# A change to a kernel

A Trainium2 kernel in Tile. Each change is traced through the code before it is run; then its result is given, and at the end why.

## The inputs

From the reference program:

~~~python
D_MODEL = 2048
BATCH = 1
SEQ = 512
DEPTH = 1
CHUNK = 64
N_MIXERS = 2
EPS = 1e-6
SSM_EXPAND = 2
D_INNER = SSM_EXPAND * D_MODEL
SSM_HEADDIM = 64
SSM_HEADS = D_INNER // SSM_HEADDIM
SSM_GROUPS = 8
SSM_HEADS_PER_GROUP = SSM_HEADS // SSM_GROUPS
SSM_STATE = 128
SSM_CONV = 4
SSD_CHUNK = CHUNK
CONV_DIM = D_INNER + 2 * SSM_GROUPS * SSM_STATE
SSM_IN = D_INNER + CONV_DIM + SSM_HEADS
DT_MIN = 1e-3
DT_MAX = 1e-1
POOL_EXPAND = 2
D_POOL = POOL_EXPAND * D_MODEL
POOL_WINDOWS = (2, 4, 8, 16)
POOL_GROUPS = len(POOL_WINDOWS)
POOL_GROUP_DIM = D_POOL // POOL_GROUPS
kernel_name = "hybrid_ssd_multiscale_pool_trunk"
_drawn_inputs = setup_inputs
def setup_inputs(seed: int = 0) -> dict:
    key = jax.random.key(seed)
    ks = jax.random.split(key, 20)
    n_a = (DEPTH + N_MIXERS - 1) // N_MIXERS
    n_b = DEPTH // N_MIXERS
    f32 = jnp.float32
    x = jax.random.normal(ks[0], (BATCH, SEQ, D_MODEL), f32)
    ln_g = 1.0 + 0.05 * jax.random.normal(ks[1], (DEPTH, D_MODEL), f32)
    final_g = 1.0 + 0.05 * jax.random.normal(ks[2], (D_MODEL,), f32)
    ssm_w_in = jax.random.normal(ks[3], (n_a, D_MODEL, SSM_IN), f32) * D_MODEL ** -0.5
    ssm_conv_w = jax.random.normal(ks[4], (n_a, SSM_CONV, CONV_DIM), f32) * SSM_CONV ** -0.5
    ssm_conv_b = 0.01 * jax.random.normal(ks[5], (n_a, CONV_DIM), f32)
    u_dt = jax.random.uniform(ks[6], (n_a, SSM_HEADS), f32)
    dt0 = jnp.exp(u_dt * (np.log(DT_MAX) - np.log(DT_MIN)) + np.log(DT_MIN))
    ssm_dt_bias = dt0 + jnp.log(-jnp.expm1(-dt0))
    ssm_a_log = jnp.log(jax.random.uniform(ks[7], (n_a, SSM_HEADS), f32, 1.0, 16.0))
    ssm_d = 1.0 + 0.1 * jax.random.normal(ks[8], (n_a, SSM_HEADS), f32)
    ssm_norm_g = 1.0 + 0.05 * jax.random.normal(ks[9], (n_a, D_INNER), f32)
    ssm_w_out = jax.random.normal(ks[10], (n_a, D_INNER, D_MODEL), f32) * D_INNER ** -0.5
    pool_w_in = jax.random.normal(ks[11], (n_b, D_MODEL, 2 * D_POOL), f32) * D_MODEL ** -0.5
    pool_w_group = jax.random.normal(ks[12], (n_b, POOL_GROUPS, POOL_GROUP_DIM, POOL_GROUP_DIM), f32) * POOL_GROUP_DIM ** -0.5
    pool_scale = 1.0 + 0.1 * jax.random.normal(ks[13], (n_b, D_POOL), f32)
    pool_w_out = jax.random.normal(ks[14], (n_b, D_POOL, D_MODEL), f32) * D_POOL ** -0.5
    return {"x": x, "ln_g": ln_g, "final_g": final_g,
            "ssm_w_in": ssm_w_in, "ssm_conv_w": ssm_conv_w, "ssm_conv_b": ssm_conv_b,
            "ssm_dt_bias": ssm_dt_bias, "ssm_a_log": ssm_a_log, "ssm_d": ssm_d,
            "ssm_norm_g": ssm_norm_g, "ssm_w_out": ssm_w_out,
            "pool_w_in": pool_w_in, "pool_w_group": pool_w_group,
            "pool_scale": pool_scale, "pool_w_out": pool_w_out}
def setup_inputs(seed=0):
    import zlib
    import numpy as np
    out = dict(_drawn_inputs(seed))
    spreads = {}
    factors = {'ssm_conv_b': 5.767}
    for name, (base, spread) in spreads.items():
        noise = np.random.default_rng([zlib.crc32(name.encode()), seed]).standard_normal(out[name].shape)
        drawn = base * np.exp(spread * noise) if base else spread * noise
        out[name] = __import__('jax').numpy.asarray(drawn.astype(out[name].dtype))
    for name, factor in factors.items():
        out[name] = (out[name] * factor).astype(out[name].dtype)
    return out
~~~

## The kernel

This version passes the check below. Lines that stand in the diff are not repeated here, as marked.

~~~python
from contextlib import ExitStack
import numpy as np
import concourse.bass as bass
import concourse.tile as tile
from concourse import mybir
from concourse._compat import with_exitstack
from concourse.masks import make_identity
F32 = mybir.dt.float32
# ... lines 9 to 15 stand in the diff
KT = DM // P
DI = 4096
G = 8
H = 64
HD = 64
NC = L // P
# ... lines 22 to 27 stand in the diff
    V, S, T, Q = nc.vector, nc.scalar, nc.tensor, nc.gpsimd
    sl = slice(None)
# ... lines 30 to 36 stand in the diff
    ps_mm = ctx.enter_context(psum("ps_mm", 2))
    ph1 = ExitStack()
# ... lines 39 to 48 stand in the diff
    V.memset(one, 1.0)
    S.activation(one, one, AF.Identity)
    par = const.tile([P, 48 * 5 + 2 * NU], F32, name="par")
    convw = par[:, 0:192].rearrange("p (t k) -> p t k", k=4)
    convb = par[:, 192:240]
    dskip = par[:, 240:240 + NU]
# ... lines 55 to 67 stand in the diff
    def rsqrt_small(dst, ssq, pool, n, width, tag, bufs=1):
        v = pool.tile([P, width], F32, name=f"{tag}_v", bufs=bufs)
        V.tensor_scalar(out=v, in0=ssq, scalar1=1.0 / n, scalar2=EPS, op0=ALU.mult, op1=ALU.add)
        r = pool.tile([P, width], F32, name=f"{tag}_r", bufs=bufs)
        S.activation(r, v, AF.Sqrt)
        V.reciprocal(r, r)
        t = pool.tile([P, width], F32, name=f"{tag}_t", bufs=bufs)
        V.tensor_tensor(out=t, in0=r, in1=r, op=ALU.mult)
        V.tensor_tensor(out=t, in0=t, in1=v, op=ALU.mult)
        V.tensor_scalar(out=t, in0=t, scalar1=-0.5, scalar2=1.5, op0=ALU.mult, op1=ALU.add)
        V.tensor_tensor(out=dst, in0=r, in1=t, op=ALU.mult)
# ... lines 79 to 117 stand in the diff
        return raw
# ... lines 119 to 137 stand in the diff
        elif k > 1:
# ... lines 139 to 155 stand in the diff
        V.tensor_tensor(out=lo[:, c, :], in0=raw[:, c, :], in1=hi[:, c, :], op=ALU.subtract)
    q0, q1 = slice(0, 4), slice(4, 8)
    for t in range(2):
        bc_raw(t, 0)
    bc_load(0, 0, q0)
    xraw[0] = load_x(0)
    bc_load(1, 0, q0)
    xraw[1] = load_x(1)
    bc_load(0, 0, q1)
    bc_load(1, 0, q1)
    xraw[2] = load_x(2)
    for k in range(KT):
        if k == 0:
            bc_split(0, 0, q0)
            split_x(0, xraw[0])
            bc_split(1, 0, q0)
        elif k % 2 == 0:
            split_x(k // 2, xraw[k // 2])
        if k % 2 == 0 and k:
            square_x(k // 2 - 1, xraw.pop(k // 2 - 1))
        if k == 2:
            for t in range(2):
                bc_split(t, 0, q1)
            xraw[3] = load_x(3)
        if k == 4:
            for t in range(2):
                bc_raw(t, 1)
                bc_load(t, 1, sl)
                if t == 0:
                    xraw[4] = load_x(4)
            xraw[5] = load_x(5)
        if k == 6:
            for t in range(2):
                bc_split(t, 1, q0)
            xraw[6] = load_x(6)
            xraw[7] = load_x(7)
        if k == 8:
            for t in range(2):
                bc_split(t, 1, q1)
        if k == 10:
            nc.sync.dma_start(par, d["par"])
            get_piece(4)
            nc.sync.dma_start(dab, d["dab"].partition_broadcast(P))
        if k == 12:
            get_piece(5)
# ... lines 201 to 212 stand in the diff
    ones = const.tile([P, P], F32, name="ones")
    Q.memset(ones, 1.0)
    Q.memset(xr[:, 0:3], 0.0)
    rtok = const.tile([P, NC], F32, name="rtok")
    rbc = const.tile([P, L], F32, name="rbc")
    def x_norm():
        pssq = ps_tr.tile([P, L], F32, name="tr")
        for c in range(NC):
            T.matmul(pssq[:, c:c + 1], sx[:, c * P:(c + 1) * P], ones[:, 0:1], start=True, stop=True)
        rsqrt_small(rtok, pssq[:, 0:NC], const, DM, NC, "rx")
        diag = sp.tile([P, NC, P], F32, name="z", bufs=2)
        for c in range(NC):
            V.tensor_scalar(out=diag[:, c, :], in0=ident, scalar1=rtok[:, c:c + 1], scalar2=None, op0=ALU.mult)
        def rest():
            prb = ps_tr.tile([P, L], F32, name="tr")
            for c in range(NC):
                T.matmul(prb[:, c * P:(c + 1) * P], ones, diag[:, c, :], start=True, stop=True)
            V.tensor_copy(out=rbc, in_=prb)
        return rest
    dt = const.tile([P, NC, H], F32, name="dt")
    cs = const.tile([P, NC, H], F32, name="cs")
    nwl = const.tile([P, NC, H], F32, name="nwl")
# ... lines 235 to 242 stand in the diff
            V.tensor_tensor(out=wa[i][:, :, H:P], in0=wd[:, c, :], in1=wa[i][:, :, 0:H], op=ALU.subtract)
        dts["w"] = wa
    def dt_mm():
# ... lines 246 to 253 stand in the diff
    def dt_softplus():
        pt = ps_tr.tile([P, NC, P], F32, name="tr")
        for c in range(NC):
            T.transpose(pt[:, c, :], dts["r"][:, c * P:(c + 1) * P], ident)
        t0 = sp.tile([P, NC, H], F32, name="z", bufs=2)
        t1 = sp.tile([P, NC, H], F32, name="y", bufs=2)
        t2 = sp.tile([P, NC, H], F32, name="z", bufs=2)
        V.tensor_tensor(out=t0, in0=pt[:, :, 0:H], in1=dtb.unsqueeze(1).to_broadcast([P, NC, H]), op=ALU.add)
        V.tensor_tensor(out=t0, in0=pt[:, :, H:P], in1=t0, op=ALU.add)
        V.scalar_tensor_tensor(out=t1, in0=t0, scalar=-1.0, in1=t0, op0=ALU.mult, op1=ALU.max)
        S.activation(t1, t1, AF.Exp, scale=-1.0)
        V.tensor_scalar(out=t2, in0=t1, scalar1=2.0, scalar2=None, op0=ALU.add)
        V.reciprocal(t2, t2)
        V.tensor_tensor(out=t1, in0=t1, in1=t2, op=ALU.mult)
        V.tensor_tensor(out=t2, in0=t1, in1=t1, op=ALU.mult)
        q = sp.tile([P, NC, H], F32, name="y", bufs=2)
        V.tensor_scalar(out=q, in0=t2, scalar1=1.0 / 17, scalar2=None, op0=ALU.mult)
        for n in (15, 13, 11, 9, 7, 5, 3):
            V.scalar_tensor_tensor(out=q, in0=q, scalar=1.0 / n, in1=t2, op0=ALU.add, op1=ALU.mult)
        V.scalar_tensor_tensor(out=q, in0=q, scalar=1.0, in1=t1, op0=ALU.add, op1=ALU.mult)
        V.tensor_scalar(out=t0, in0=t0, scalar1=0.0, scalar2=None, op0=ALU.max)
        V.scalar_tensor_tensor(out=dt, in0=q, scalar=2.0, in1=t0, op0=ALU.mult, op1=ALU.add)
        S.activation(expa, expa, AF.Exp)
        V.scalar_tensor_tensor(out=t1, in0=dt, scalar=-1.0, in1=expa.unsqueeze(1).to_broadcast([P, NC, H]),
                               op0=ALU.mult, op1=ALU.mult)
        dts["a"] = t1
    def dt_sums():
        pc = ps_tr.tile([P, NC, H], F32, name="tr")
        T.matmul(pc, tri, dts["a"], start=True, stop=True)
# ... lines 283 to 306 stand in the diff
            V.scalar_tensor_tensor(out=ca, in0=xr[:, k:k + L], scalar=convw[:, t, k:k + 1], in1=ca,
# ... lines 308 to 348 stand in the diff
            nc.sync.dma_start(ecs[hh * HD:hh * HD + HD, :], escr[2 * u + hh, :].partition_broadcast(HD))
# ... lines 350 to 474 stand in the diff
            V.scalar_tensor_tensor(out=lo[:, j, :], in0=yr[:, j, :], scalar=ng[:, kk:kk + 1],
                                   in1=h[:, j, :].bitcast(F32), op0=ALU.mult, op1=ALU.subtract)
        return h, lo
# ... lines 478 to 492 stand in the diff
    add(b0 + 3, dt_load)
    add(b0 + 10, norm_a)
    add(b0 + 16, norm_b)
    add(b0 + 16, dt_mm)
    add(b0 + 30, g_bt, 0)
    add(b0 + 26, dt_softplus)
# ... lines 499 to 505 stand in the diff
                get_piece(2 * n + k // 8 + 2)
            run(n * KT + k)
            if ps is None:
                ps = ps_mm.tile([P, L], F32, name="mm")
            mm_k(ps, pieces[2 * n + k // 8], k % 8, k)
            if k % 8 == 7:
                del pieces[2 * n + k // 8]
        if n == 2:
# ... lines 514 to 524 stand in the diff
        for k in range(n):
            (hi, lo), (yh, yl) = w[k // 2], ys[blk[k // 2]]
            hi, lo, yh, yl = hi[:, k % 2, :], lo[:, k % 2, :], yh[:, k % 2, tt], yl[:, k % 2, tt]
            T.matmul(ps, yh, hi, start=k == 0, stop=False)
            T.matmul(ps, yh, lo, start=False, stop=False)
            T.matmul(ps, yl, hi, start=False, stop=k == n - 1)
    def y_norm():
        pssq = ps_tr.tile([P, L], F32, name="tr")
        for c in range(NC):
            T.matmul(pssq[:, c:c + 1], sx[:, c * P:(c + 1) * P], ones[:, 0:1], start=True, stop=True)
        rsqrt_small(ry, pssq[:, 0:NC], const, DI, NC, "ry")
    ry = const.tile([P, NC], F32, name="ry")
    ps_o = ps_mm
    add(max(ev) + 8, y_norm)
    wlast = []
    def last_piece(i):
        raw = load_piece(wo_src(blocks[-1][i % 2], i // 2), OSH)
        hi = fp.tile(OSH, F32R, name=f"hi{i}") if i < 7 else op.tile(OSH, F32R, name="hi")
        lo = fp.tile(OSH, F32R, name=f"lo{i}") if i < 7 else op.tile(OSH, F32R, name="lo")
        S.copy(out=hi, in_=raw)
# ... lines 545 to 557 stand in the diff
                    ys[1] = load_y(1)
                if s == 2 and t % 2 == 0 and kb and len(blocks[kb + 1]) > t // 2:
                    p = blocks[kb + 1][t // 2]
                    ys[p] = load_y(p)
                for k in range(2 * nb):
                    run(step)
                    step += 1
                c = slice(s * L, (s + 1) * L)
                a = acc[t][:, c]
                if kb == 2 + t:
                    xt = fp.tile([P, L], F32, name="xt", bufs=3)
# ... lines 569 to 575 stand in the diff
                    V.tensor_tensor(out=a, in0=ps, in1=a, op=ALU.add)
# ... lines 577 to 591 stand in the diff
        xg = acc[t - 1] if t else fp.tile([P, DM], F32, name="xg")
        for s in range(4):
            ps = ps_o.tile([P, L], F32, name="mm")
            mm_o(ps, blocks[-1], wlast[2 * s:2 * s + 2], t)
            a = acc[t][:, s * L:(s + 1) * L]
            V.scalar_tensor_tensor(out=a, in0=ps, scalar=ry[:, t:t + 1], in1=a, op0=ALU.mult, op1=ALU.add)
            sq = fp.tile([P, L], F32, name="sq", bufs=2)
            S.activation(sq, a, AF.Square, accum_out=ss[:, s:s + 1])
            V.tensor_tensor(out=xg[:, s * L:(s + 1) * L], in0=a, in1=fg[:, s * L:(s + 1) * L], op=ALU.mult)
        s1 = fp.tile([P, 1], F32, name="s1", bufs=2)
        V.tensor_reduce(out=s1, in_=ss, axis=mybir.AxisListType.X, op=ALU.add)
        ro = fp.tile([P, 1], F32, name="ro", bufs=2)
        rsqrt_small(ro, s1, fp, DM, 1, "ro", 2)
        n = 2 if t < NC - 1 else 4
        for i in range(n):
            c = slice(i * (DM // n), (i + 1) * (DM // n))
            if i < n - 1:
                V.tensor_scalar(out=xg[:, c], in0=xg[:, c], scalar1=ro, scalar2=None, op0=ALU.mult)
            else:
                S.activation(xg[:, c], xg[:, c], AF.Identity, scale=ro)
            (nc.sync, nc.scalar)[i // (n - 1)].dma_start(out[t * P:(t + 1) * P, c], xg[:, c])
def layout(x, ln_g, final_g, w_in, conv_w, conv_b, dt_bias, a_log, dsk, norm_g, w_out):
    c = np.ascontiguousarray
    w = w_in[0]
    return {
        "x": c(x[0]),
        "xT": c(x[0].T.reshape(KT, P, L).transpose(1, 0, 2)),
        "lng": c(ln_g[0].reshape(KT, P).T),
        "fg": c(final_g),
        "wi": c(w[:, :10240].reshape(KT, P, 80, P).transpose(2, 1, 0, 3)),
        "wdt": c(w[:, 10240:].reshape(KT, P, H).transpose(1, 0, 2)),
        "par": c(np.concatenate([conv_w[0].reshape(4, 48, P).transpose(2, 1, 0).reshape(P, 192),
                                 conv_b[0].reshape(48, P).T, np.repeat(dsk[0], HD).reshape(NU, P).T,
                                 norm_g[0].reshape(NU, P).T], axis=1)),
        "dab": c(np.concatenate([dt_bias[0], a_log[0]])),
        "wo": c(w_out[0].reshape(G, 4, P, 4, L).transpose(0, 3, 2, 1, 4)),
    }
def kernel(x, ln_g, final_g, ssm_w_in, ssm_conv_w, ssm_conv_b, ssm_dt_bias, ssm_a_log, ssm_d,
           ssm_norm_g, ssm_w_out, **unused):
    import concourse.bacc as bacc
# ... lines 632 to 638 stand in the diff
    with tile.TileContext(nc) as tc:
        mamba_layer(tc, d, out)
    r = run_bass_kernel_spmd(nc, [{f"in_{n}": a for n, a in arrays.items()}], core_ids=[0])
    return r.results[0]["out"].reshape(1, L, DM)
~~~

## The check

Each version is built for the chip and then run in the instruction-level simulator with its race detector on. The run must end, and the outputs must be finite and agree with the reference within bounds. A version can fail by a data race, a semaphore race, a deadlock, NaN or inf, wrong values, a read of memory that it has not written, or a refusal by the build. The simulator fills memory that was never written with NaN and refuses most reads of bytes that still belong to an earlier tile. Tile gives a tile its slot at its first write; tiles of one tag take their slots in the order in which the code first writes them, while other ready work may be reordered; a deadlock over slots is found when the kernel is built. The race detector takes semaphore waits and drains, with what follows from them, as order. Queue order serves between TensorE's matmuls and transposes, except in the row-tile case below; on another engine it does not order a compute instruction's write after an earlier compute instruction's read, whatever the distance. It also counts as data races, when nothing orders them, two engines on one PSUM bank and 32-partition quadrant, reads included; two matmuls from different row tiles of one tiling mode into one bank and quadrant; and two Pool instructions in which different Q7 cores both read or both write the same 16 partitions, the cores being counted from each operand's start partition. A wait on an engine's compute instruction covers its earlier compute instructions. Most reads of SBUF or PSUM bytes last written under another tensor's name are refused, padding included.

## Change 1, to the kernel above

~~~diff
--- before.py
+++ after.py
@@ -9,7 +9,7 @@
 F32R = mybir.dt.float32r
 AF = mybir.ActivationFunctionType
 ALU = mybir.AluOpType
-MANUAL = {mybir.EngineType.PE, mybir.EngineType.SP}
+MANUAL = {mybir.EngineType.PE, mybir.EngineType.SP, mybir.EngineType.Pool}
 P = 128
 L = 512
 DM = 2048
@@ -22,6 +22,8 @@
 UPG = 4
 NU = G * UPG
 EPS = 1e-6
+KH = KT // 2
+LH = L // 2
 @with_exitstack
 def mamba_layer(ctx: ExitStack, tc: tile.TileContext, d: dict, out: bass.AP):
     nc = tc.nc
@@ -30,7 +32,6 @@
     ctx.enter_context(tc.manual_schedule(engines=MANUAL))
     const = ctx.enter_context(tc.tile_pool(name="const", bufs=1))
     wp = ctx.enter_context(tc.tile_pool(name="wp", bufs=3))
-    yp0 = ctx.enter_context(tc.tile_pool(name="yp0", bufs=1))
     dram = ctx.enter_context(tc.tile_pool(name="dram", bufs=1, space=bass.MemoryType.DRAM))
     def psum(name, bufs):
         return tc.tile_pool(name=name, bufs=bufs, space=bass.MemoryType.PSUM)
@@ -39,10 +40,10 @@
     sp = ph1.enter_context(tc.tile_pool(name="ssd", bufs=1))
     phx = ExitStack()
     xp = phx.enter_context(tc.tile_pool(name="xhat", bufs=1, side="right"))
+    ps_q = ph1.enter_context(psum("ps_q", 1))
     ps_tr = ph1.enter_context(psum("ps_tr", 2))
     ps_yd = ph1.enter_context(psum("ps_yd", 1))
     ps_yo = ph1.enter_context(psum("ps_yo", 1))
-    ps_st = ph1.enter_context(psum("ps_st", 1))
     lng = const.tile([P, KT], F32, name="lng")
     S.dma_start(lng, d["lng"])
     one = const.tile([P, 1], F32, name="one")
@@ -55,13 +56,13 @@
     ng = par[:, 240 + NU:240 + 2 * NU]
     dab = const.tile([P, 2 * H], F32, name="dab")
     dtb, expa = dab[:, 0:H], dab[:, H:2 * H]
-    def load_piece(src, shape):
-        raw = wp.tile(shape, F32, name="raw", bufs=2)
+    def load_piece(src, shape, name="ra"):
+        raw = wp.tile(shape, F32, name=name, bufs=1 if name == "rb" else 2)
         nc.sync.dma_start(raw, src)
         return raw
-    def split_piece(raw, shape, pool):
-        hi = pool.tile(shape, F32R, name="hi")
-        lo = pool.tile(shape, F32R, name="lo")
+    def split_piece(raw, shape, pool, names=("hi", "lo"), bufs=None):
+        hi = pool.tile(shape, F32R, name=names[0], bufs=bufs)
+        lo = pool.tile(shape, F32R, name=names[1], bufs=bufs)
         S.copy(out=hi, in_=raw)
         V.tensor_tensor(out=lo, in0=raw, in1=hi, op=ALU.subtract)
         return hi, lo
@@ -79,39 +80,45 @@
     yscr = [dram.tile([P, UPG, L], F32, name=f"yscr{g}") for g in range(G)]
     cscr = dram.tile([H, L], F32, name="cscr")
     escr = dram.tile([H, 2 * P], F32, name="escr")
-    seq = [("B", 0), ("C", 0)]
+    NPL = 8
+    seq = [(("B", 0), ("C", 0))]
     for u in range(NU):
         if u % UPG == 2 and u + 2 < NU:
-            seq += [("B", u // UPG + 1), ("C", u // UPG + 1)]
-        seq += [("x", u), ("z", u)]
+            seq.append((("B", u // UPG + 1), ("C", u // UPG + 1)))
+        seq.append((("x", u), ("z", u)))
+    plain = [s for pair in (seq[0], seq[1], seq[2], seq[3]) for s in pair]
+    quads = seq[NPL // 2:]
     tile_of = {"z": 0, "x": 32, "B": 64, "C": 72}
-    at = {s: i for i, s in enumerate(seq)}
+    QS = 28
+    at = {s: i * KT for i, s in enumerate(plain)}
+    for i, pair in enumerate(quads):
+        for s in pair:
+            at[s] = NPL * KT + i * QS
+    END = NPL * KT + len(quads) * QS
     WSH = [P, 8, P]
     OSH = [P, 2, L]
     blocks = [[0], [1]] + [[p, p + 1] for p in range(2, 16, 2)]
     wo_order = [(p, s) for blk in blocks[:-1] for s in range(4) for p in blk]
     def wo_src(p, s):
         return d["wo"][p // 2, s, :, p % 2 * 2:p % 2 * 2 + 2, :]
-    NP = 2 * len(seq)
     pieces = {}
-    def w_src(n):
-        kind, i = seq[n // 2]
-        return d["wi"][tile_of[kind] + i, :, (n % 2) * 8:(n % 2) * 8 + 8, :]
+    opieces = {}
+    rtag = ("ra", "ra", "rb", "rc")
+    def w_half(s, half):
+        kind, i = s
+        return d["wi"][tile_of[kind] + i, :, half * 8:half * 8 + 8, :]
     def get_piece(n):
-        if n in pieces or n >= NP + len(wo_order):
-            return
-        if n < NP:
-            pieces[n] = split_piece(load_piece(w_src(n), WSH), WSH, wp)
-        else:
-            p, s = wo_order[n - NP]
-            pieces[n] = split_piece(load_piece(wo_src(p, s), OSH), OSH, op if n % 4 == 3 else wp)
-    xh = [xp.tile([P, L], F32R, name=f"xh{k}") for k in range(KT)]
-    xl = [xp.tile([P, L], F32R, name=f"xl{k}") for k in range(KT)]
+        if n < 2 * NPL and n not in pieces:
+            pieces[n] = split_piece(load_piece(w_half(plain[n // 2], n % 2), WSH, rtag[n % 4]), WSH, wp)
+    def get_out(n, name="ra"):
+        if n < len(wo_order) and n not in opieces:
+            opieces[n] = split_piece(load_piece(wo_src(*wo_order[n]), OSH, name), OSH, op if n % 4 == 3 else wp)
+    xh = xp.tile([P, KT, L], F32R, name="xh")
+    xl = xp.tile([P, KT, L], F32R, name="xl")
+    SSH = [P, 4, LH]
     xr = sp.tile([P, L + 3], F32, name="xr")
-    xbuf = [("csb", 2), ("csb", 2), ("m", 2), ("msh", 1), ("msl", 1)]
     def load_x(k2):
-        name, bufs = xbuf[k2 % 5]
-        raw = sp.tile([P, 2, L], F32, name=name, bufs=bufs)
+        raw = xp.tile([P, 2, L], F32, name=f"s{k2}")
         n = 2 if k2 else 1
         for j in range(0, 2, n):
             nc.sync.dma_start(raw[:, j:j + n, :], d["xT"][:, 2 * k2 + j:2 * k2 + j + n, :])
@@ -119,19 +126,15 @@
     def split_x(k2, raw):
         for j in range(2):
             k = 2 * k2 + j
-            S.activation(xh[k], raw[:, j, :], AF.Identity, scale=lng[:, k:k + 1])
-            V.scalar_tensor_tensor(out=xl[k], in0=raw[:, j, :], scalar=lng[:, k:k + 1],
-                                   in1=xh[k].bitcast(F32), op0=ALU.mult, op1=ALU.subtract)
+            S.activation(xh[:, k, :], raw[:, j, :], AF.Identity, scale=lng[:, k:k + 1])
+            V.scalar_tensor_tensor(out=xl[:, k, :], in0=raw[:, j, :], scalar=lng[:, k:k + 1],
+                                   in1=xh[:, k, :].bitcast(F32), op0=ALU.mult, op1=ALU.subtract)
     sx = const.tile([P, L], F32, name="sx")
     sqs = []
-    sqbuf = [(n, 2) for n in ("xs", "bc", "y", "z", "csth", "cstl") for _ in range(2)] + \
-        [(n, 1) for n in ("bsl", "bsh")] + [("xd", 2), ("xdth", 2)]
     def square_x(k2, raw):
         for j in range(2):
-            name, bufs = sqbuf[2 * k2 + j]
-            sq = sp.tile([P, L], F32, name=name, bufs=bufs)
-            S.activation(sq, raw[:, j, :], AF.Square)
-            sqs.append(sq)
+            S.activation(raw[:, j, :], raw[:, j, :], AF.Square)
+            sqs.append(raw[:, j, :])
     def add_x(k):
         if k == 0:
             V.tensor_tensor(out=sx, in0=sqs[0], in1=sqs[1], op=ALU.add)
@@ -139,17 +142,17 @@
             V.tensor_tensor(out=sx, in0=sx, in1=sqs[k], op=ALU.add)
     def mm_k(ps, w, k8, k):
         hi, lo = w
-        T.matmul(ps, hi[:, k8, :], xh[k], start=k == 0, stop=False)
-        T.matmul(ps, hi[:, k8, :], xl[k], start=False, stop=False)
-        T.matmul(ps, lo[:, k8, :], xh[k], start=False, stop=k == KT - 1)
-    ps_bc = ps_yd.tile([P, 2, L], F32, name="yd")
+        T.matmul(ps, hi[:, k8, :], xh[:, k, :], start=k == 0, stop=False)
+        T.matmul(ps, hi[:, k8, :], xl[:, k, :], start=False, stop=False)
+        T.matmul(ps, lo[:, k8, :], xh[:, k, :], start=False, stop=k == KT - 1)
+    ps_bc = [ps_tr.tile([P, L], F32, name="tr"), ps_yd.tile([P, L], F32, name="yd")]
     w0, raws, xraw = {}, {}, {}
     def bc_raw(t, half):
-        raws[t, half] = wp.tile(WSH, F32, name="raw", bufs=2)
-        pool, a, b = (yp0, "yh", "yl") if t and half else (wp, "hi", "lo")
-        w0[t, half] = (pool.tile(WSH, F32R, name=a), pool.tile(WSH, F32R, name=b))
+        raws[t, half] = wp.tile(WSH, F32, name=rtag[2 * half + t], bufs=1 if half > t else 2)
+        names, bufs = (("h1h", "h1l"), 1) if t and half else (("hi", "lo"), None)
+        w0[t, half] = [wp.tile(WSH, F32R, name=n, bufs=bufs) for n in names]
     def bc_load(t, half, c):
-        nc.sync.dma_start(raws[t, half][:, c, :], w_src(2 * t + half)[:, c, :])
+        nc.sync.dma_start(raws[t, half][:, c, :], w_half(plain[t], half)[:, c, :])
     def bc_split(t, half, c):
         raw, (hi, lo) = raws[t, half], w0[t, half]
         S.copy(out=hi[:, c, :], in_=raw[:, c, :])
@@ -201,12 +204,12 @@
         if k == KT - 1:
             square_x(KT // 2 - 1, xraw.pop(KT // 2 - 1))
         for t in range(2):
-            mm_k(ps_bc[:, t, :], w0[t, k // 8], k % 8, k)
+            mm_k(ps_bc[t], w0[t, k // 8], k % 8, k)
     ident = const.tile([P, P], F32, name="ident")
     make_identity(nc, ident)
     mask = const.tile([P, 3, P], F32, name="mask")
     Q.memset(mask, 1.0)
-    for i in (0, 2):
+    for i in (0, 1):
         Q.affine_select(out=mask[:, i, :], in_=mask[:, i, :], compare_op=ALU.is_ge, fill=0.0, base=0,
                         pattern=[[1, P]], channel_multiplier=-1)
     tri = mask[:, 0, :]
@@ -235,8 +238,8 @@
     win = const.tile([P, 2, H], F32, name="win")
     dts = {}
     def dt_load():
-        wd = load_piece(d["wdt"], [P, KT, HD])
-        wa = [sp.tile([P, KT // 2, P], F32R, name=n) for n in ("msh", "msl")]
+        wd = load_piece(d["wdt"], [P, KT, HD], "rb")
+        wa = [sp.tile([P, KT // 2, P], F32R, name=n) for n in ("csb", "m")]
         for i in range(2):
             c = slice(i * 8, i * 8 + 8)
             S.copy(out=wa[i][:, :, 0:H], in_=wd[:, c, :])
@@ -246,8 +249,8 @@
         ps = ps_tr.tile([P, L], F32, name="tr")
         for k in range(KT):
             w = dts["w"][k // 8][:, k % 8, :]
-            T.matmul(ps, w, xh[k], start=k == 0, stop=False)
-            T.matmul(ps, w, xl[k], start=False, stop=k == KT - 1)
+            T.matmul(ps, w, xh[:, k, :], start=k == 0, stop=False)
+            T.matmul(ps, w, xl[:, k, :], start=False, stop=k == KT - 1)
         dr = sp.tile([P, L], F32, name="y", bufs=2)
         V.tensor_tensor(out=dr, in0=ps, in1=rbc, op=ALU.mult)
         dts["r"] = dr
@@ -283,24 +286,23 @@
         V.tensor_copy(out=cs, in_=pc)
         pl = ps_tr.tile([P, NC, H], F32, name="tr")
         T.matmul(pl, ones, dts["a"], start=True, stop=True)
-        V.tensor_tensor(out=nwl, in0=cs, in1=pl, op=ALU.subtract)
-        V.tensor_tensor(out=win[:, 0, :], in0=nwl[:, 0, :], in1=pl[:, 1, :], op=ALU.subtract)
+        V.tensor_tensor(out=nwl, in0=pl, in1=cs, op=ALU.subtract)
+        V.tensor_tensor(out=win[:, 0, :], in0=nwl[:, 0, :], in1=pl[:, 1, :], op=ALU.add)
         V.tensor_copy(out=win[:, 1, :], in_=nwl[:, 1, :])
-        S.activation(win, win, AF.Exp, scale=-1.0)
+        S.activation(win, win, AF.Exp)
     def dt_spread():
         pct = ps_tr.tile([H, NC, P], F32, name="tr")
         for c in range(NC):
             T.transpose(pct[:, c, :], cs[:, c, :], ident)
-        cst = sp.tile([H, NC, P], F32, name="xd", bufs=2)
+        cst = sp.tile([H, NC, P], F32, name="y", bufs=2)
         V.tensor_copy(out=cst, in_=pct)
         nc.sync.dma_start(cscr, cst.rearrange("h c l -> h (c l)"))
         ec = sp.tile([H, 2, P], F32, name="y", bufs=2)
         S.activation(ec[:, 0, :], cst[:, 2, :], AF.Exp)
         S.activation(ec[:, 1, :], cst[:, 3, :], AF.Exp, bias=cst[:, 2, P - 1:P])
         nc.sync.dma_start(escr, ec.rearrange("h c l -> h (c l)"))
-    def conv_silu(ps, t, name, bufs):
-        V.tensor_tensor(out=xr[:, 3:L + 3], in0=ps, in1=rbc, op=ALU.mult)
-        ca = sp.tile([P, L], F32, name=name, bufs=bufs)
+    def conv_silu(t, name):
+        ca = sp.tile([P, L], F32, name=name, bufs=2)
         V.tensor_scalar(out=ca, in0=xr[:, 3:L + 3], scalar1=convw[:, t, 3:4], scalar2=convb[:, t:t + 1],
                         op0=ALU.mult, op1=ALU.add)
         for k in range(3):
@@ -308,41 +310,41 @@
                                    op0=ALU.mult, op1=ALU.add)
         S.activation(ca, ca, AF.Silu)
         return ca
+    def normed(ps):
+        V.tensor_tensor(out=xr[:, 3:L + 3], in0=ps, in1=rbc, op=ALU.mult)
     def split(src, shape, name, bufs=1):
         hi = sp.tile(shape, F32R, name=name + "h", bufs=bufs)
         lo = sp.tile(shape, F32R, name=name + "l", bufs=bufs)
         S.copy(out=hi, in_=src)
         V.tensor_tensor(out=lo, in0=src, in1=hi, op=ALU.subtract)
         return hi, lo
-    def mm3(o, a, b, sa, sb):
-        T.matmul(o, a[0][sa], b[0][sb], start=True, stop=False)
-        T.matmul(o, a[0][sa], b[1][sb], start=False, stop=False)
-        T.matmul(o, a[1][sa], b[0][sb], start=False, stop=True)
     gr = [dict() for _ in range(G)]
     un = [dict() for _ in range(NU)]
-    def g_b(g, ps):
-        gr[g]["Bs"] = conv_silu(ps, 32 + g, "bc", 2)
-        gr[g]["B"] = split(gr[g]["Bs"], [P, L], "bs")
+    def g_b(g):
+        gr[g]["B"] = conv_silu(32 + g, "bc")
     def g_bt(g):
         pbt = ps_tr.tile([P, 2, P], F32, name="tr")
         for c in range(2):
-            T.transpose(pbt[:, c, :], gr[g]["Bs"][:, c * P:(c + 1) * P], ident)
-        gr[g]["Bt"] = split(pbt, [P, 2, P], "bt", 2)
-    def g_c(g, ps):
-        gr[g]["C"] = split(conv_silu(ps, 40 + g, "bc", 2), [P, L], "cst", 2)
+            T.transpose(pbt[:, c, :], gr[g]["B"][:, c * P:(c + 1) * P], ident)
+        Bt = sp.tile([P, 2, P], F32, name="bt", bufs=2)
+        S.copy(out=Bt, in_=pbt)
+        gr[g]["Bt"] = Bt
+    def g_c(g):
+        gr[g]["C"] = conv_silu(40 + g, "bc")
+        gr[g]["Cs"] = split(gr[g]["C"][:, LH:L], [P, LH], "cst", 2)
     def g_cb(g):
         cbm = sp.tile([P, 2, 3, P], F32, name="cbm")
+        B, C = gr[g]["B"], gr[g]["C"]
         for i in range(2):
             pcb = ps_tr.tile([P, 3, P], F32, name="tr")
             s0 = slice(i * 2 * P, i * 2 * P + P)
             s1 = slice(i * 2 * P + P, (i + 1) * 2 * P)
-            l2 = slice(i * 2 * P, (i + 1) * 2 * P)
-            mm3(pcb[:, 0:2, :], gr[g]["B"], gr[g]["C"], (sl, s0), (sl, l2))
-            mm3(pcb[:, 2, :], gr[g]["B"], gr[g]["C"], (sl, s1), (sl, s1))
+            T.matmul(pcb[:, 0::2, :], B[:, s0], C[:, i * 2 * P:(i + 1) * 2 * P], start=True, stop=True)
+            T.matmul(pcb[:, 1, :], B[:, s1], C[:, s1], start=True, stop=True)
             V.tensor_tensor(out=cbm[:, i], in0=pcb, in1=mask, op=ALU.mult)
         gr[g]["cbm"] = cbm
     def u_load(u):
-        csb = sp.tile([P, 2, L], F32, name="csb", bufs=2)
+        csb = sp.tile([P, 2, L], F32, name="csb")
         nc.sync.dma_start(csb, cscr[2 * u:2 * u + 2, :].partition_broadcast(P))
         ecs = sp.tile([P, 2 * P], F32, name="ecs", bufs=3)
         for hh in range(2):
@@ -350,125 +352,214 @@
         un[u]["csb"], un[u]["ecs"] = csb, ecs
     def u_decay(u):
         csb, h0, cbm = un[u]["csb"], 2 * u, gr[u // UPG]["cbm"]
-        m = sp.tile([P, 2, 6 * P], F32, name="m", bufs=2)
-        ma = m[:, :, 0:4 * P].rearrange("p c (h l) -> p c h l", h=2)
-        mb = m[:, :, 4 * P:6 * P].rearrange("p c (h l) -> p c h l", h=2)
+        m = sp.tile([P, 2, 6, P], F32, name="m")
         for i in range(2):
             for hh in range(2):
                 h = h0 + hh
                 la = csb[:, hh, i * 2 * P:i * 2 * P + P]
                 lb = csb[:, hh, i * 2 * P + P:(i + 1) * 2 * P]
-                for o, l, b in ((ma[:, i, hh, 0:P], la, cs[:, 2 * i, h:h + 1]),
-                                (ma[:, i, hh, P:2 * P], lb, nwl[:, 2 * i, h:h + 1]),
-                                (mb[:, i, hh, :], lb, cs[:, 2 * i + 1, h:h + 1])):
-                    if i == 0:
-                        S.activation(o, l, AF.Relu, scale=-1.0, bias=b)
-                    else:
-                        V.tensor_scalar(out=o, in0=l, scalar1=b, scalar2=0.0, op0=ALU.subtract, op1=ALU.min)
-        S.activation(m[:, 0, :], m[:, 0, :], AF.Exp, scale=-1.0)
-        S.activation(m[:, 1, :], m[:, 1, :], AF.Exp)
-        for i in range(2):
-            V.tensor_tensor(out=ma[:, i], in0=ma[:, i], op=ALU.mult,
-                            in1=cbm[:, i, 0:2, :].rearrange("p b l -> p (b l)").unsqueeze(1).to_broadcast([P, 2, 2 * P]))
-            V.tensor_tensor(out=mb[:, i], in0=mb[:, i], op=ALU.mult,
-                            in1=cbm[:, i, 2, :].unsqueeze(1).to_broadcast([P, 2, P]))
+                S.activation(m[:, i, hh, :], la, AF.Relu, scale=-1.0, bias=cs[:, 2 * i, h:h + 1])
+                S.activation(m[:, i, 2 + hh, :], lb, AF.Relu, scale=-1.0, bias=cs[:, 2 * i + 1, h:h + 1])
+                S.activation(m[:, i, 4 + hh, :], lb, AF.Exp, bias=nwl[:, 2 * i, h:h + 1])
+        S.activation(m[:, :, 0:4, :], m[:, :, 0:4, :], AF.Exp, scale=-1.0)
+        m6 = m.rearrange("p c (b h) l -> p (c b) h l", h=2)
+        V.tensor_tensor(out=m6, in0=m6, op=ALU.mult,
+                        in1=cbm.rearrange("p c b l -> p (c b) l").unsqueeze(2).to_broadcast([P, 6, 2, P]))
         un[u]["m"] = m
-    def u_x(u, ps):
-        un[u]["xs"] = conv_silu(ps, u, "xs", 2)
+    def u_x(u):
+        un[u]["xs"] = conv_silu(u, "xs")
     def u_xt(u):
         xs, h0 = un[u]["xs"], 2 * u
         pt = ps_tr.tile([P, NC, 2, HD], F32, name="tr")
         for c in range(NC):
             T.transpose(pt[:, c], xs[:, c * P:(c + 1) * P], ident)
-        xd = sp.tile([P, NC, 2, HD], F32, name="xd", bufs=2)
+        xd = sp.tile([P, NC, 2, HD], F32, name="xd")
         V.tensor_tensor(out=xd, in0=pt, in1=dt[:, :, h0:h0 + 2].unsqueeze(3).to_broadcast([P, NC, 2, HD]),
                         op=ALU.mult)
-        if u % 2 == 0:
-            un[u]["xws"] = [sp.tile([P, 2, 2, 2, HD], F32R, name=n) for n in ("xwsh", "xwsl")]
-        hi, lo = [x[:, :, u % 2] for x in un[u - u % 2]["xws"]]
         xw = sp.tile([P, 2, 2, HD], F32, name="xw")
         V.tensor_tensor(out=xw, in0=xd[:, 0:2],
                         in1=win[:, :, h0:h0 + 2].unsqueeze(3).to_broadcast([P, 2, 2, HD]), op=ALU.mult)
-        S.copy(out=hi, in_=xw)
-        V.tensor_tensor(out=lo, in0=xw, in1=hi, op=ALU.subtract)
-        un[u]["xd"] = xd
+        un[u]["xd"], un[u]["xw"] = xd, xw
     def u_state(u):
-        pst = ps_st.tile([P, 4 * HD], F32, name="st")
-        Bt, xw = gr[u // UPG]["Bt"], un[u]["xws"]
-        terms = [(Bt[0], xw[0]), (Bt[0], xw[1]), (Bt[1], xw[0])]
+        pyo = ps_yo.tile([P, 3, P], F32, name="yo")
+        Bt, xw = gr[u // UPG]["Bt"], un[u]["xw"]
         for c in range(2):
-            for i, (a, b) in enumerate(terms):
-                T.matmul(pst, a[:, c, :], b[:, c].rearrange("p u h d -> p (u h d)"), start=c + i == 0, stop=c + i == 3)
-        st = split(pst, [P, 4 * HD], "sts")
-        for i in range(2):
-            un[u + i]["sts"] = [x[:, i * 2 * HD:(i + 1) * 2 * HD] for x in st]
+            T.matmul(pyo[:, 2, :], Bt[:, c, :], xw[:, c].rearrange("p h d -> p (h d)"), start=c == 0, stop=c == 1)
+        un[u]["sts"] = split(pyo[:, 2, :], [P, P], "sts")
+        un[u]["pyo"] = pyo
     def u_yd(u):
         pyd = ps_yd.tile([P, 2, 2 * P], F32, name="yd")
         xs, x, m = un[u]["xs"], un[u]["xd"], un[u]["m"]
         for i in range(2):
             for hh in range(2):
                 r = slice(hh * HD, hh * HD + HD)
-                T.matmul(pyd[r, i, :], x[:, 2 * i, hh, :], m[:, i, hh * 2 * P:(hh + 1) * 2 * P],
+                T.matmul(pyd[r, i, :], x[:, 2 * i, hh, :], m[:, i, hh::4, :],
                          start=i == 0, stop=False, skip_group_check=True)
             for hh in range(2):
                 r = slice(hh * HD, hh * HD + HD)
-                T.matmul(pyd[r, i, P:2 * P], x[:, 2 * i + 1, hh, :], m[:, i, (4 + hh) * P:(5 + hh) * P],
+                T.matmul(pyd[r, i, P:2 * P], x[:, 2 * i + 1, hh, :], m[:, i, 2 + hh, :],
                          start=False, stop=i == 1, skip_group_check=True)
         y = sp.tile([P, L], F32, name="y", bufs=2)
         V.scalar_tensor_tensor(out=y, in0=xs, scalar=dskip[:, u:u + 1], in1=pyd.rearrange("p c l -> p (c l)"),
                                op0=ALU.mult, op1=ALU.add)
         un[u]["y"] = y
-    def u_z(u, ps):
-        z = sp.tile([P, L], F32, name="z", bufs=2)
-        V.tensor_tensor(out=z, in0=ps, in1=rbc, op=ALU.mult)
-        S.activation(z, z, AF.Silu)
-        un[u]["z"] = z
     def u_yo(u):
-        y, ecs = un[u]["y"], un[u]["ecs"]
-        pyo = ps_yo.tile([P, 2 * P], F32, name="yo")
-        mm3(pyo, un[u]["sts"], gr[u // UPG]["C"], (sl,), (sl, slice(2 * P, L)))
+        y, ecs, z = un[u]["y"], un[u]["ecs"], un[u]["z"]
+        pyo = un[u]["pyo"].rearrange("p b l -> p (b l)")[:, 0:2 * P]
+        (ah, al), (bh, bl) = un[u]["sts"], gr[u // UPG]["Cs"]
+        T.matmul(pyo, ah, bh, start=True, stop=False)
+        T.matmul(pyo, ah, bl, start=False, stop=False)
+        T.matmul(pyo, al, bh, start=False, stop=True)
         V.tensor_tensor(out=ecs, in0=pyo, in1=ecs, op=ALU.mult)
         V.tensor_tensor(out=y[:, 2 * P:L], in0=y[:, 2 * P:L], in1=ecs, op=ALU.add)
-        V.tensor_tensor(out=y, in0=y, in1=un[u]["z"], op=ALU.mult)
+        V.tensor_tensor(out=y, in0=y, in1=z, op=ALU.mult)
         nc.sync.dma_start(yscr[u // UPG][:, u % UPG, :], y)
-        sq = un[u]["z"]
         if u == 0:
             S.activation(sx, y, AF.Square)
         else:
-            S.activation(sq, y, AF.Square)
-            V.tensor_tensor(out=sx, in0=sx, in1=sq, op=ALU.add)
+            S.activation(z, y, AF.Square)
+            V.tensor_tensor(out=sx, in0=sx, in1=z, op=ALU.add)
+    lo_, hi_ = slice(0, LH), slice(LH, L)
+    form = {}
+    def x_forms(g, j):
+        k = 4 * g + 2 * j
+        n1, n2 = [(sp if n in ("csb", "m") else wp).tile([P, 2, L], F32, name=n, bufs=1)
+                  for n in (("csb", "m"), ("h1h", "h1l"))[j]]
+        for n, k0 in ((n1, k), (n2, KH + k)):
+            nc.sync.dma_start(n, d["xT"][:, k0:k0 + 2, :])
+            for i in range(2):
+                S.activation(n[:, i, :], n[:, i, :], AF.Identity, scale=lng[:, k0 + i:k0 + i + 1])
+        if j == 0:
+            for f, s in ((1, 0), (2, 4), (4, 8)):
+                form[f, g] = [xp.tile(SSH, F32R, name=f"s{s + 2 * g + i}") for i in range(2)]
+        jj = slice(2 * j, 2 * j + 2)
+        t = wp.tile([P, 2, 2, LH], F32, name="rc", bufs=2)
+        t1, t2 = t[:, 0], t[:, 1]
+        def put(f, t):
+            hi, lo = [x[:, jj, :] for x in form[f, g]]
+            S.copy(out=hi, in_=t)
+            V.tensor_tensor(out=lo, in0=t, in1=hi, op=ALU.subtract)
+        V.tensor_tensor(out=t1, in0=n2[:, :, hi_], in1=n1[:, :, hi_], op=ALU.subtract)
+        V.scalar_tensor_tensor(out=t2, in0=t1, scalar=-1.0, in1=n1[:, :, lo_], op0=ALU.mult, op1=ALU.subtract)
+        put(1, t1)
+        V.scalar_tensor_tensor(out=t1, in0=t2, scalar=-1.0, in1=n2[:, :, lo_], op0=ALU.mult, op1=ALU.subtract)
+        put(2, t2)
+        put(4, t1)
+    def x_form3(j):
+        kk = slice(2 * j, 2 * j + 2)
+        h, lo = xh[:, kk, hi_], xl[:, kk, hi_]
+        t = sp.tile([P, 2, LH], F32, name="y", bufs=2)
+        V.tensor_tensor(out=t, in0=xh[:, kk, lo_], in1=h, op=ALU.subtract)
+        V.tensor_tensor(out=t, in0=t, in1=xl[:, kk, lo_], op=ALU.add)
+        V.tensor_tensor(out=t, in0=t, in1=lo, op=ALU.subtract)
+        S.copy(out=h, in_=t)
+        V.tensor_tensor(out=lo, in0=t, in1=h, op=ALU.subtract)
+    def q_split(n, f, own=False):
+        raw = qs[n][f]
+        qs[n, f] = split_piece(raw, WSH, wp, *((("h1h", "h1l"), 1) if own else ()))
+    def q_load(n, f, half, tile_, name):
+        qs.setdefault(n, {})[f] = load_piece(w_half(quads[n][tile_], half), WSH, name)
+    def q_add(n, f, old, half, tile_):
+        raw = qs[n][old]
+        nc.gpsimd.dma_start(raw, w_half(quads[n][tile_], half), accum_op=ALU.add)
+        qs[n][f] = raw
+    qs = {}
+    def q_events(n):
+        b = NPL * KT + n * QS
+        for o, f, a in ((-34, q_load, ("R11", 0, 0, "ra")), (-15, q_split, ("R11", True)),
+                        (-15, q_add, ("T1", "R11", 0, 1)), (-2, q_split, ("T1",)),
+                        (-2, q_add, ("T2", "T1", 1, 1)), (13, q_split, ("T2",)),
+                        (13, q_add, ("T4", "T2", 1, 0)), (24, q_split, ("T4",)),
+                        (-7, q_load, ("R12", 0, 1, "rb")), (-6, q_add, ("T3", "R12", 1, 1)),
+                        (21, q_split, ("T3",)),
+                        (-10, q_load, ("R21", 1, 0, "rc")), (1, q_split, ("R21",)),
+                        (2, q_load, ("R22", 1, 1, "rc")), (17, q_split, ("R22",))):
+            add(b + o, f, n, *a)
+    def operand(f, k):
+        if f in (1, 2, 4):
+            return [x[:, k % 4, :] for x in form[f, k // 4]]
+        k0, tt = {11: (0, lo_), 3: (0, hi_), 12: (KH, lo_), 22: (KH, hi_)}[f]
+        return [x[:, k0 + k, tt] for x in (xh, xl)]
+    def product(ps, w, f, first, step):
+        for k in range(KH):
+            if k % 2 == 0:
+                run(step + k // 2)
+            hi, lo = w()
+            ah, al = operand(f, k)
+            T.matmul(ps, hi[:, k, :], ah, start=first and k == 0, stop=False, skip_group_check=True)
+            T.matmul(ps, hi[:, k, :], al, start=False, stop=False, skip_group_check=True)
+            T.matmul(ps, lo[:, k, :], ah, start=False, stop=k == KH - 1, skip_group_check=True)
+    def pair(n, prev):
+        b = NPL * KT + n * QS
+        (kp, ip), (kq, iq) = quads[n]
+        A = ps_mm.tile([P, L], F32, name="mm")
+        s_, r_ = [x[:, (n % 2) * LH:(n % 2) * LH + LH] for x in SR]
+        sn = sp.tile([P, 2, LH], F32, name="sn")
+        zq = xr[:, 3:L + 3] if kq == "C" else sp.tile([P, L], F32, name="z", bufs=2)
+        W = lambda f: lambda: qs[n, f]
+        product(s_, W("R11"), 11, True, b)
+        S.copy(out=A[:, lo_], in_=s_)
+        if prev:
+            prev(b + 4)
+        product(r_, W("T1"), 1, True, b + 8)
+        S.copy(out=sn[:, 1, :], in_=r_)
+        product(A[:, lo_], W("R21"), 12, False, b + 12)
+        product(s_, W("T2"), 2, False, b + 16)
+        S.copy(out=sn[:, 0, :], in_=s_)
+        product(r_, W("R22"), 4, False, b + 20)
+        V.tensor_tensor(out=zq[:, lo_], in0=r_, in1=sn[:, 0, :], op=ALU.add)
+        product(s_, W("T3"), 3, False, b + 24)
+        V.tensor_tensor(out=zq[:, hi_], in0=s_, in1=sn[:, 1, :], op=ALU.add)
+        S.copy(out=A[:, hi_], in_=s_)
+        if kq == "C":
+            V.scalar_tensor_tensor(out=zq, in0=zq, scalar=-1.0, in1=rbc, op0=ALU.mult, op1=ALU.mult)
+            g_c(iq)
+        else:
+            V.tensor_tensor(out=zq, in0=zq, in1=rbc, op=ALU.mult)
+            S.activation(zq, zq, AF.Silu, scale=-1.0)
+            un[iq]["z"] = zq
+        def last(step):
+            product(A[:, hi_], W("T4"), 22, False, step)
+            normed(A)
+            (g_b if kp == "B" else u_x)(ip)
+            qs.pop(n)
+        return last
     ev = {}
     def add(step, f, *a):
         ev.setdefault(step, []).append((f, a))
     for g in range(1, G):
-        b = at["B", g] * KT
-        add(b + (27 if g > 1 else 31), g_bt, g)
-        add(b + (76 if g > 1 else 80), g_cb, g)
-    usual = [-14, 10, 31, 40, 41, 39, 44, 47]
-    ramp = [[57, 62, 54, 83, 84], [28, 56, 48, 84, 85, 73, 88, 92], [-10, 22, 33, 44, 45],
-            [-6, 14, 31, 40, 41, 39, 44, 47]]
+        add(at["B", g] + (30 if ("B", g) in plain else 50), g_bt, g)
+        add(at["x", 4 * g] + 24, g_cb, g)
+    ramp = [[57, 62, 54, 73, 84, 90], [48, 57, 48, 66, 82, 88]]
     for u in range(NU):
-        b = at["x", u] * KT
-        w = ramp[u] if u < len(ramp) else usual
-        for o, f in zip((*w[:3], w[4]), (u_load, u_decay, u_xt, u_yd)):
-            add(b + o, f, u)
-        if u % 2:
-            add(b + w[5], u_state, u - 1)
-            add(b + w[6], u_yo, u - 1)
-            add(b + w[7], u_yo, u)
+        w = ramp[u] if u < len(ramp) else [24, 38, 50, 58, 61, 66]
+        for o, f in zip(w, (u_load, u_decay, u_xt, u_state, u_yd, u_yo)):
+            add(at["x", u] + o, f, u)
+    for n in range(len(quads)):
+        q_events(n)
+    for i in range(4):
+        add(49 + 7 * i, x_forms, i // 2, i % 2)
+        add(120 + 2 * i, x_form3, i)
     def run(step):
         for f, a in ev.pop(step, ()):
             f(*a)
     def finish(n, ps):
-        kind, i = seq[n]
-        {"B": g_b, "C": g_c, "x": u_x, "z": u_z}[kind](i, ps)
+        kind, i = plain[n]
+        if kind == "z":
+            z = sp.tile([P, L], F32, name="z", bufs=2)
+            V.tensor_tensor(out=z, in0=ps, in1=rbc, op=ALU.mult)
+            S.activation(z, z, AF.Silu)
+            un[i]["z"] = z
+        else:
+            normed(ps)
+            {"B": g_b, "C": g_c, "x": u_x}[kind](i)
     def load_y(p):
-        pool = yp0 if p % 4 == 0 else fp if p % 4 == 3 else op
-        yr = (yp0 if p == 0 else op).tile([P, 2, L], F32, name="yr", bufs=1)
+        pool = wp if p % 4 == 0 else fp if p % 4 == 3 else op
+        yr = (wp if p == 0 else op).tile([P, 2, L], F32, name="ra" if p == 0 else "yr", bufs=1 + (p == 0))
         nc.sync.dma_start(yr, yscr[p // 2][:, p % 2 * 2:p % 2 * 2 + 2, :])
         bufs = 2 if p % 4 in (1, 2) else 1
-        h = pool.tile([P, 2, L], F32R, name="yh", bufs=bufs)
-        lo = pool.tile([P, 2, L], F32R, name="yl", bufs=bufs)
+        h = pool.tile([P, 2, L], F32R, name="h1h" if p % 4 == 0 else "yh", bufs=bufs)
+        lo = pool.tile([P, 2, L], F32R, name="h1l" if p % 4 == 0 else "yl", bufs=bufs)
         for j in range(2):
             kk = 2 * p + j
             S.activation(h[:, j, :], yr[:, j, :], AF.Identity, scale=ng[:, kk:kk + 1])
@@ -478,15 +569,17 @@
     ys = {}
     def first_y():
         ys[0] = load_y(0)
-    add(len(seq) * KT - 56, first_y)
+    add(END - QS + 8, first_y)
+    add(END - 9, get_out, 0, "rc")
+    add(END - 4, get_out, 1, "rb")
     b0 = 2 * KT
     st = {}
     def norm_a():
         st["rest"] = x_norm()
     def norm_b():
         st["rest"]()
-        finish(0, ps_bc[:, 0, :])
-        finish(1, ps_bc[:, 1, :])
+        finish(0, ps_bc[0])
+        finish(1, ps_bc[1])
         finish(2, st["x0"])
     for k in range(KT):
         add(b0 + k // 2, add_x, k)
@@ -499,7 +592,7 @@
     add(b0 + 37, g_cb, 0)
     add(b0 + 53, dt_sums)
     add(b0 + 56, dt_spread)
-    for n in range(2, len(seq)):
+    for n in range(2, NPL):
         ps = None
         for k in range(KT):
             if k % 8 == 0:
@@ -514,11 +607,15 @@
             st["x0"] = ps
         else:
             finish(n, ps)
+    prev = None
+    SR = [ps_q.tile([P, L], F32, name=x) for x in ("S", "R")]
+    for n in range(len(quads)):
+        prev = pair(n, prev)
+    prev(END)
     phx.close()
-    assert NP + 3 not in pieces
     op = ctx.enter_context(tc.tile_pool(name="op", bufs=1, side="right"))
     acc = [op.tile([P, DM], F32, name=f"acc{t}") for t in range(NC)]
-    step = len(seq) * KT
+    step = END + 4
     def mm_o(ps, blk, w, t):
         tt = slice(t * P, (t + 1) * P)
         n = 2 * len(blk)
@@ -545,13 +642,13 @@
         V.tensor_tensor(out=lo, in0=raw, in1=hi, op=ALU.subtract)
         wlast.append((hi, lo))
     fp = None
-    n0 = NP
+    n0 = 0
     for kb, blk in enumerate(blocks[:-1]):
         nb = len(blk)
         for s in range(4):
             for t in range(NC):
                 if t % 2 == 0 and (nb == 2 or t == 0):
-                    get_piece(n0 + 2 + t // 2)
+                    get_out(n0 + 2 + t // 2)
                 if kb > 3 and s % 2 and t == 1 and len(wlast) < 7:
                     last_piece(len(wlast))
                 if kb == 0 and s == 0 and t == 1:
@@ -569,7 +666,7 @@
                     nc.sync.dma_start(xt, d["x"][t * P:(t + 1) * P, c])
                     V.scalar_tensor_tensor(out=a, in0=a, scalar=ry[:, t:t + 1], in1=xt, op0=ALU.mult, op1=ALU.add)
                 ps = ps_o.tile([P, L], F32, name="mm")
-                mm_o(ps, blk, [pieces[n0 + i] for i in range(nb)], t)
+                mm_o(ps, blk, [opieces[n0 + i] for i in range(nb)], t)
                 if kb == 0:
                     S.copy(out=a, in_=ps)
                 elif kb <= t + 1:
@@ -577,15 +674,15 @@
                 else:
                     V.scalar_tensor_tensor(out=a, in0=ps, scalar=ry[:, t:t + 1], in1=a, op0=ALU.mult, op1=ALU.add)
             for i in range(nb):
-                del pieces[n0 + i]
+                del opieces[n0 + i]
             n0 += nb
-        if kb == 0:
-            assert not ev
-            ph1.close()
-            ps_o = ctx.enter_context(psum("ps_o", 6))
-            fp = ctx.enter_context(tc.tile_pool(name="fp", bufs=1))
-            fg = fp.tile([P, DM], F32, name="fg")
-            nc.sync.dma_start(fg, d["fg"].partition_broadcast(P))
+            if kb == 1 and s == 1:
+                assert not ev
+                ph1.close()
+                ps_o = ctx.enter_context(psum("ps_o", 6))
+                fp = ctx.enter_context(tc.tile_pool(name="fp", bufs=1))
+                fg = fp.tile([P, DM], F32, name="fg")
+                nc.sync.dma_start(fg, d["fg"].partition_broadcast(P))
     last_piece(7)
     for t in range(NC):
         ss = fp.tile([P, 4], F32, name="ss", bufs=2)
@@ -632,7 +729,7 @@
     from concourse.bass_utils import run_bass_kernel_spmd
     arrays = layout(*[np.asarray(a) for a in (x, ln_g, final_g, ssm_w_in, ssm_conv_w, ssm_conv_b,
                                               ssm_dt_bias, ssm_a_log, ssm_d, ssm_norm_g, ssm_w_out)])
-    nc = bacc.Bacc("TRN2", target_bir_lowering=False, num_devices=1)
+    nc = bacc.Bacc("TRN2", target_bir_lowering=False, num_devices=1, dynamic_dma_scratch_size=1024)
     d = {n: nc.dram_tensor(f"in_{n}", a.shape, mybir.dt.from_np(a.dtype), kind="ExternalInput").ap()
          for n, a in arrays.items()}
     out = nc.dram_tensor("out", (L, DM), F32, kind="ExternalOutput").ap()
~~~

### Trace

1. Hunks in order.
 - `MANUAL` gains Pool; `KH = 8`, `LH = 256`.
 - Pool `yp0` goes. `ps_q` (tags S, R) arrives and `ps_st` goes.
 - Weight tags become `ra` (2), `rb` (1), `rc` (2), plus `h1h`/`h1l` (1).
 - Eight plain tiles (steps 0..127), then 28-step quads.
 - `xh`/`xl` become single tiles; raw x sits in `s0..s7`, squared in place.
 - `ps_bc` is one `tr` tile and one `yd` tile.
 - The mask order and the sign of `nwl` change; `cst` moves to tag `y`.
 - B·C and state products become plain fp32; `m`, `csb`, `xd` get one buffer.
 - New: `x_forms`, `x_form3`, `q_*`, `pair`, with Pool accumulating DMAs.
 - New event offsets; `load_y` uses `wp`; `opieces`; `ph1` closes at `kb == 1 and s == 1`; DMA scratch is 1024.

2. Does the seven-product scheme give the right sums? Let weights be a, b (tile p, K halves 0 and 1) and c, d (tile q); activations e, f (half 0, lo/hi tokens) and g, h (half 1).
 - `q_add` gives T1=a+c, T2=a+c+d, T4=a+b+c+d, T3=c+d.
 - Forms: 1=h−f, 2=f−h−e, 4=e+h−f−g, 3=e−f.
 - A lo = ae+bg, correct.
 - r+sn0 = (a+c)(h−f)+d(e+h−f−g)+ae+(a+c+d)(f−h−e) = −ce−dg.
 - After T3, s = a(f−h)−(c+d)h. Adding sn1 gives −cf−dh; adding T4·h gives af+bh.
 - The negated q is undone by `scalar=-1.0` for C and `scale=-1.0` in the Silu for z. Algebra closes.

3. `S.copy(out=A[:, lo_], in_=s_)` seeds a bank, then `product(A[:, lo_], ..., False, ...)` adds with no start. The Trainium skill's PSUM page says ScalarE writes leave the written-bits alone, and a start-less matmul adds only where the bit is set. Are they set? `ps_mm` has two slots. Plain n=2..7 writes six tiles into them, each started by `start=k == 0` over all 512 columns. No matmul into A has start, so the bits remain set. A hi is seeded and added to likewise. Closed.

4. S and R halves alternate by `n % 2`, and a start clears the whole bank. Pair n+1's R11 start follows pair n's T3 in PE order; no group of the other half is still accumulating. T2 and T3 add onto R11's half with no start between. V and S both read `s_`; it is one tensor, and Tile serializes same-bank accesses. Banks: mm 2, q 2, tr 2, yd 1, yo 1 = 8.

5. `ps_bc[0]` holds a `tr` slot until `norm_b`. `pssq` takes the other; `prb` takes pssq's after `rsqrt_small` reads it. `finish(0)` then frees the first. A free slot exists at each step.

6. Mask and m. `pcb[:, 0::2, :]` puts (s0,l0) in block 0 and (s0,l1) in block 2; block 1 is (s1,s1). Triangles at 0 and 1 fit. `m[:, i, hh::4, :]` picks hh and 4+hh: the diagonal block and the off-diagonal one. `m6` pairs (b h) with cbm's b. `nwl = pl - cs`, so `Exp(lb + nwl)` has exponent at most 0; `win` follows. Closed.

7. In-place `x_form3` at steps 120, 122, 124, 126 overwrites hi tokens of k 0..7. The last plain tile, C1, runs steps 112..127 and reads k 0..7 at 112..119, before it in the code. Product 3 reads the new value; products 11 and 12 read lo tokens; 22 reads k 8..15. Closed.

8. `x_forms` at 49, 56, 63, 70. csb/m were last used by `dt_mm` at 48, and `h1h` by the first pieces. `s0..s7` were last read by `add_x`, steps 32..39; `s8..s11` are fresh. Each form is written over both jj halves before the first product.

9. Weight slots over one pair.
 - `hi`/`lo` (3): T1 −2, R21 1, T2 13, R22 17, T3 21, T4 24; used at 8, 12, 16, 20, 24, 32. At 1: T4 of the previous pair, T1, R21, exactly three. At 13 the previous T4 (done at 7) and T1 (done at 11) are free. At 24 R22 is done by 23.
 - `ra` (2): life −34..24 is 58 steps against 56. Does the load at b+22 for n+2 deadlock? SP waits for T4's split, which needs the Pool add issued at 13 and PE work through b+19. None of these needs an SP instruction after that load. It only stalls.
 - `h1h`: split at −15, used 0..3; next split at 13.

10. `q_add` writes `raw` in place while `q_split` reads it, and then the DMA reads its own destination. The DMA page warns that accumulates need the earlier access complete. Both go through the same tile, so Tile emits waits from split readers, the earlier load and the earlier add. Program order is split, then add. The accumulate is on the Pool queue, as that page demands, fp32 both sides.

11. One-buffer `xd`: u_xt(1) is at 64+48=112 but u_yd(0) at 32+84=116. Deadlock? PE's transpose goes to `pt`; V's write of xd waits. PE continues to 116, reads xd(0) and frees it, since nothing on PE between needs xd(1). VectorE is not manual. Closes.
 Others: `m` 38..61, next 66; `csb` 24..38, next 52; `pyo` 58..66, next 86; `cbm` rewritten at x+24 after the last decay at x+10.

12. Events skipped? Pair 0 has no prev, so steps 132..135 never run. Events near: 130, 141, 145, 146, 149; none falls there. The end: last yo END+38, y_norm END+46; blocks 0 and half of 1 run END+4..END+51, so `assert not ev` holds. `load_y(3)` into fp comes at s==2, after fp opens.

13. Space in bytes, during quads.
 - const: 64+32+1216+512+512+1536+512+32+2048+2048+3072+512+96+32+96 = 12320.
 - wp: 24576+8192+4096+8192+8192 = 53248.
 - xp: 65536+49152 = 114688.
 - sp: 2080+4096+6144+4096+4096+3072+4096+2048+4096+3072+4096+2048+1024+1024+2048 = 47136.
 - Sum 227392 against about 228,200. It fits by about 800 bytes with the smaller scratch. Whether the small scratch suffices for 128-row descriptors: per engine about nine per side per DMA for a plain copy, 16 B each, small against 1024.

14. Tail: `get_out(0)` at END−9 takes R21's slot; `get_out(1)` waits for T3, used by END−1. `load_y(0)` takes h1h after R11's product and the `ra` slot freed at b−4. Closed.

15. No fault follows from the printed lines. The riskiest access is the start-less add onto A, closed by the six plain tiles' starts across both `ps_mm` slots; next is the margin of about 800 bytes. The forecast is a pass.

Verdict before the run: it passes the check (chance of passing: 80 in 100).

### Result

The version passed the check. It also gave the right result on a Trainium2 chip.

## Why change 1 passed

A near version deadlocked:

~~~text
DeadlockException: Deadlock detected!
Tile xd_822 (needed by I-823, InstTensorCopy from kernel.py::298) is waiting for a slot of tag 'xd' (without tag= or offset=, a tile's tag is its name) of pool 'ssd' (bufs=1); all of that tag's slots are held by xd_801.
If the tiles on a line above must be live at the same time, raise bufs= for their tag or give some of them another tag.
  line 734, in kernel: with tile.TileContext(nc) as tc:
~~~

From that version to this one (the hunks that bear on the fault; 6 others are left out):

~~~diff
--- before.py
+++ after.py
@@ -295,5 +295,5 @@
         for c in range(NC):
             T.transpose(pct[:, c, :], cs[:, c, :], ident)
-        cst = sp.tile([H, NC, P], F32, name="xd")
+        cst = sp.tile([H, NC, P], F32, name="y", bufs=2)
         V.tensor_copy(out=cst, in_=pct)
         nc.sync.dma_start(cscr, cst.rearrange("h c l -> h (c l)"))
~~~

The weakest place is the now single-buffered tag `xd`, with `u_xt(0)` running before `dt_spread`. x0 starts at step 32, so `u_xt(0)` runs at 32+54=86 and `add(b0 + 56, dt_spread)` at 88. Only `u_yd(0)`, at 116, releases that `xd`. It needs `m`, which `u_decay(0)` builds at 94 from the `csb` loaded at 89 from `cscr`, and `cscr` is filled from `cst`.

The near version had `cst = sp.tile([H, NC, P], F32, name="xd")`. Its message names `xd_822`, needed by an `InstTensorCopy`, against `xd_801` holding the tag's only slot. By the hunk's numbering, line 298 is `V.tensor_copy(out=cst, in_=pct)`, so `xd_822` is `cst`; the holder is the `xd` of `u_xt(0)`, the only tile of that tag that the printed code writes before it. The writer of `cst` then waits for a tile whose last reader depends on `cst`, a cycle.

Here `cst` uses `name="y", bufs=2`. Its earlier `y` tiles are `dr` and `q`, finished in `dt_softplus`, and `t1`, last read by `dt_sums` at 85. `cst` and `ec` therefore each find a slot. In the kernel before the change, `bufs=2` on `xd` held both tiles.

The deciding rule, one slot held until its tile's last reader, comes from the message and the tag code. The near version gave no program; this one was also right on the chip.

The trace in hindsight. The forecast was right. Step 11 came closest to the deciding place: it tested `xd` between `u_xt(1)` at 112 and `u_yd(0)` at 116. The older pair on that tag, `u_xt(0)` at 86 and `dt_spread` at 88, was not tested; step 1 only recorded that "`cst` moves to tag `y`", and no step counted the `y` slots. The seven-product algebra of step 2, the seeded bank of step 3 and the margin of about 800 bytes of step 13 recount correctly. Step 13's adequacy of the smaller DMA scratch rested on an assumed "about nine per side per DMA"; the build and the chip run settle that doubt for this kernel.

To carry over. When a change cuts a tag to one buffer, list every tile of that tag in first-write order, including a one-off setup tile, and check that none feeds the last reader of the tile before it.
